# A change to a kernel

A Trainium2 kernel in Tile. Each change is traced through the code before it is run; then its result is given, and at the end why.

## The inputs

From the reference program:

~~~python
D_MODEL = 1024
BATCH = 1
SEQ = 256
DEPTH = 2
CTX_LEN = 256
GRID_W = 64
Q_BLOCK = 128
ROPE_THETA = 10000.0
NORM_EPS = 1e-6
HY_WIDTH = D_MODEL // 4
HY_SHORT = 3
HY_EMB = 33
HY_FILTER_HIDDEN = 64
HY_FAST_DECAY = 0.3
HY_SLOW_DECAY = 1.5
HY_DECAY_TARGET = 1e-2
DIFF_HEADS = 4
DIFF_WIDTH = D_MODEL // 4
DIFF_V_DIM = DIFF_WIDTH // DIFF_HEADS
DIFF_QK_DIM = DIFF_V_DIM // 2
GQA_HEAD_DIM = 64
GQA_WIDTH = D_MODEL // 2
GQA_HEADS = GQA_WIDTH // GQA_HEAD_DIM
GQA_KV_HEADS = GQA_HEADS // 4
GQA_REP = GQA_HEADS // GQA_KV_HEADS
MIX_WIDTH = HY_WIDTH + DIFF_WIDTH + GQA_WIDTH
OFF_DQ = 3 * HY_WIDTH
OFF_DK = OFF_DQ + 2 * DIFF_HEADS * DIFF_QK_DIM
OFF_DV = OFF_DK + 2 * DIFF_HEADS * DIFF_QK_DIM
OFF_GQ = OFF_DV + DIFF_WIDTH
OFF_GK = OFF_GQ + GQA_WIDTH
OFF_GV = OFF_GK + GQA_KV_HEADS * GQA_HEAD_DIM
IN_COLS = OFF_GV + GQA_KV_HEADS * GQA_HEAD_DIM
IN_SPLITS = [OFF_DQ, OFF_DK, OFF_DV, OFF_GQ, OFF_GK, OFF_GV]
D_FF = 256 * math.ceil(8 * D_MODEL / 3 / 256)
~~~

The reference program's inputs, by name, type and shape:

~~~text
x: float32 [1, 256, 1024]
c: float32 [1, 1024]
ctx: float32 [1, 256, 1024]
c_ctx: float32 [1024]
w_ada: float32 [2, 1024, 6144]
b_ada: float32 [2, 6144]
g_mix: float32 [2, 1024]
g_ffn: float32 [2, 1024]
w_in: float32 [2, 1024, 2304]
w_out: float32 [2, 1024, 1024]
hy_conv_w: float32 [2, 3, 768]
hy_conv_b: float32 [2, 768]
hy_w1: float32 [2, 33, 64]
hy_b1: float32 [2, 64]
hy_w2: float32 [2, 64, 64]
hy_b2: float32 [2, 64]
hy_w3: float32 [2, 64, 512]
hy_freq: float32 [2, 64]
hy_skip: float32 [2, 256]
diff_lq1: float32 [2, 32]
diff_lk1: float32 [2, 32]
diff_lq2: float32 [2, 32]
diff_lk2: float32 [2, 32]
diff_subln: float32 [2, 64]
gqa_qnorm: float32 [2, 64]
gqa_knorm: float32 [2, 64]
ffn_wg: float32 [1, 1024, 2816]
ffn_wu: float32 [1, 1024, 2816]
ffn_wd: float32 [1, 2816, 1024]
moe_router: float32 [1, 1024, 8]
moe_wg: float32 [1, 8, 1024, 3584]
moe_wu: float32 [1, 8, 1024, 3584]
moe_wd: float32 [1, 8, 3584, 1024]
g_final: float32 [1024]
~~~

## The kernel

This version passes the check below. Parts that the changes do not touch are left out, as marked.

~~~python
import math
from contextlib import ExitStack
import numpy as np
import concourse.bass as bass
import concourse.tile as tile
from concourse import mybir
from concourse._compat import with_exitstack
F32 = mybir.dt.float32
F32R = mybir.dt.float32r
I32 = mybir.dt.int32
AF = mybir.ActivationFunctionType
OP = mybir.AluOpType
AX = mybir.AxisListType
PSUM = bass.MemoryType.PSUM
D = 1024
KC = D // 128
SEQ = 256
DEPTH = 2
HY = 256
DFF = 2816
NE = 8
DFFE = 3584
EPS = 1e-6
DH, DQK, DV = 4, 32, 64
GH, GKV, GD = 8, 2, 64
OFF_DQ, OFF_DK, OFF_DV, OFF_GQ, OFF_GK = 768, 1024, 1280, 1536, 2048
R_CW, R_CB, R_SKIP, R_SUB, R_B1, R_B2, R_FREQ, R_GM, R_GF, R_BA = 0, 18, 24, 26, 27, 28, 29, 30, 38, 46
R_ALL = 94
MAGIC = 12582912.0
TWO_PI_HI = 6.28125
# ... lines 31 to 43 stand in the diff
    V, S, G, PE = nc.vector, nc.scalar, nc.gpsimd, nc.tensor
    def show(name, ap):
        if dbg is not None and name in dbg:
            nc.sync.dma_start(dbg[name], ap)
    def show4(name, aps):
        if dbg is not None and name in dbg:
            for t, ap in enumerate(aps):
                nc.sync.dma_start(dbg[name][:, t], ap)
    dr = ctx.enter_context(tc.tile_pool(name="spill", bufs=1, space=bass.MemoryType.DRAM))
    kq = ctx.enter_context(tc.tile_pool(name="keep", bufs=1))
    pa = ExitStack()
    kp = pa.enter_context(tc.tile_pool(name="consts", bufs=1))
    psum = pa.enter_context(tc.tile_pool(name="psum", bufs=2, space=PSUM))
    def bank(group, dt=F32):
        return psum.tile([128, 512], dt, name="ps" + group, tag=group, bufs=4 if group == "a" else 2)
    def run(g):
        for _ in g:
            pass
    def merge(*streams):
        done = [0] * len(streams)
        while True:
            left = [(done[j] / n, j) for j, (_, n) in enumerate(streams) if done[j] < n]
            if not left:
                break
            j = min(left)[1]
            next(streams[j][0], None)
            done[j] += 1
        for g, _ in streams:
# ... lines 72 to 75 left out
    def fr(ap):
        return ap.bitcast(F32)
# ... lines 78 to 84 left out
    identr = kq.tile([128, 128], F32R, name="identr")
    V.tensor_copy(identr, kc1[:, 0:128])
    nhalf = kq.tile([128, 16], F32, name="nhalf")
    V.memset(nhalf, -0.5)
    cst = kp.tile([128, KC, 32], F32, name="cst")
    V.memset(cst, 0.0)
    rT, gn, lam = [], [], []
    for i in range(DEPTH):
        rT.append(kp.tile([128, 128], F32, name=f"rT{i}"))
        ps = bank("t")
        PE.transpose(ps[:, 0:128], rows[:, i], ident)
# ... lines 96 to 100 left out
    def head_params():
        nc.sync.dma_start(vecs, I["p_vecs"].rearrange("(o l) c -> o l c", o=1).to_broadcast([128, 2, 256]))
        nc.sync.dma_start(rope, I["k_rope"].rearrange("(t p) c -> p t c", p=128))
        for i in range(DEPTH):
            V.tensor_scalar(vecs[:, i, 0:64], vecs[:, i, 0:64], -GD ** -0.5, None, op0=OP.mult)
            gn.append(vecs[:, i, 0:128].rearrange("p (a d) -> p a d", a=2))
            lam.append(kp.tile([128, 1], F32, name=f"lam{i}"))
# ... lines 108 to 116 left out
    def filters():
        with tc.tile_pool(name="flt", bufs=1) as fp:
# ... lines 119 to 132 left out
            for j in range(4):
# ... lines 134 to 136 left out
                S.activation(t[:, 0], raw, AF.Copy)
                G.tensor_sub(t[:, 1], raw, fr(t[:, 0]))
                dft.append(t)
                yield
            a = feat
            for w, r in ((w1.rearrange("k l n -> k (l n)"), R_B1), (w2, R_B2)):
                ps = bank("s")
                PE.matmul(ps[:, 0:256], w, a, start=True, stop=True)
                y = fp.tile([128, 256], F32, name="y", tag="hh")
                k = fp.tile([128, 256], F32, name="k", tag="hl")
# ... lines 147 to 149 left out
                G.tensor_scalar(k, k, MAGIC, None, op0=OP.subtract)
# ... lines 151 to 156 left out
            for i in range(DEPTH):
                o = slice(64 * i, 64 * i + 64)
                hd = []
                for t in range(2):
                    ps = bank("s")
                    PE.matmul(ps, a[o, 128 * t:128 * t + 128], w3[o], start=True, stop=True)
                    hd.append(fp.tile([128, 512], F32, name="hd", tag="hd", bufs=2))
                    V.tensor_mul(hd[t], ps, dec[:, t])
                    yield
                Hf[i] = dr.tile([128, 2, 2, 256], F32, name=f"hf{i}")
                for j in range(2):
# ... lines 168 to 173 left out
                    hh = fp.tile([128, 2, 256], F32R, name="hh", tag="hh")
                    hl = fp.tile([128, 2, 256], F32R, name="hl", tag="hl")
# ... lines 176 to 189 left out
    wp = pa.enter_context(tc.tile_pool(name="w", bufs=2))
    wk = pa.enter_context(tc.tile_pool(name="wk", bufs=2))
    up = pa.enter_context(tc.tile_pool(name="up", bufs=1))
# ... lines 193 to 196 left out
    def wload(src, a, b, raw=None):
        raw = wraw(src, a, b) if raw is None else raw
        hi = wp.tile([128, a, b], F32R, name="whi", tag="whi")
        lo = wp.tile([128, a, b], F32R, name="wlo", tag="wlo")
# ... lines 201 to 203 left out
    def rows_k(w, c0, n, k0=0, k1=KC):
        return w[128 * k0:128 * k1, c0:c0 + n].rearrange("(k p) n -> p k n", p=128)
    def mm3(ps, l, r, first, last):
        PE.matmul(ps, l[0], r[0], start=first, stop=False)
        PE.matmul(ps, l[0], r[1], start=False, stop=False)
        PE.matmul(ps, l[1], r[0], start=False, stop=last)
    held, ada_tag = {}, ["t"]
# ... lines 211 to 225 left out
    def ada_cols(i, v, r=None, *pool, hbs=(0, 1)):
        yield from ada_part(i, v, *pool, hbs=hbs)
        adp = held.pop((i, v)) if 1 in hbs else held[i, v]
        ps = bank("t")
        k0, k1 = 4 * hbs[0], 4 * hbs[-1] + 4
# ... lines 231 to 252 left out
    def ada_sum(i, v, n, then, *args):
        acc = [wk.tile([128, D], F32, name="acc", tag="aTl" if s else "aTh") for s in range(n)]
        for k in range(KC):
            for hb in range(2):
                sl = slice(512 * hb, 512 * hb + 512)
                raw = wk.tile([128, 512], F32, name="raw", tag="t2k", bufs=4)
                c0 = D * v + 512 * hb
# ... lines 260 to 269 left out
    def sum_cols(i, v, acc, ones, r=None):
        n = len(acc)
        ps = bank("t")
# ... lines 273 to 293 left out
    def load_x(s):
        xs = [wk.tile([128, D], F32, name="xn", tag="aTl" if s else "aTh") for _ in range(2)]
# ... lines 296 to 298 left out
    def normed(H, s, xs=None):
        ss = wk.tile([128, 2, 2], F32, name="ss", tag="ss", bufs=2)
        rs = wk.tile([128, 2], F32, name="rs", tag="rs", bufs=2)
        if xs is None:
            srcs = H[2 * s:2 * s + 2]
            xs = [wk.tile([128, D], F32, name="xn", tag="aTl" if s else "aTh") for _ in range(2)]
        else:
            srcs = xs
        for hb in range(2):
            for t in range(2):
                sq = wk.tile([128, 512], F32, name="sq", tag="e", bufs=5)
# ... lines 310 to 317 left out
        ps = bank("ts"[k2 % 2])
# ... lines 319 to 333 left out
        for s, xs in enumerate(xss):
            for k2 in range(KC // 2):
                modulate(s, turn_x(xs, k2), k2, col_a, col_b, uh, ul)
    def xblock(u, w, c0, n, tiles, take, pst=None, done=0):
# ... lines 338 to 340 left out
        for k0 in range(done, KC, kc):
            hi, lo = wload(rows_k(w, c0, n, k0, k0 + kc), kc, n)
# ... lines 343 to 365 left out
    def evac(dst, src):
        evac_n[0] += 1
        if evac_n[0] % 2:
            S.activation(dst, src, AF.Copy)
        else:
            V.tensor_copy(dst, src)
# ... lines 372 to 383 left out
        ps = bank("t")
        for c in range(nk):
            PE.transpose(ps[:, 128 * c:128 * c + 128], a[:, 128 * c:128 * c + 128], ident)
        at = half_of("aTh")
# ... lines 388 to 403 left out
    def mixer(i, u, streams, pools, begun, first, extra):
# ... lines 405 to 408 left out
        def take_dqk(t, ps):
# ... lines 410 to 424 left out
            for g in range(0 if isq else 2, 4):
# ... lines 426 to 428 left out
                dst = (qT if g < 2 else kT)[:, 4 * (g % 2):4 * (g % 2) + 4, 128 * t:128 * t + 128]
# ... lines 430 to 497 left out
        def head_norm(src, nh, t, j):
            sq = wk.tile([128, nh, GD], F32, name="hsq", tag="t2k", bufs=4)
            ss = wk.tile([128, nh], F32, name="hss", tag=f"hss{j}", bufs=2)
# ... lines 501 to 512 left out
        def take_gq(g):
            def take(t, ps):
                r = head_norm(ps[:, 0:256].rearrange("p (h d) -> p h d", d=GD), 4, t, 0)
                st = wk.tile([128, 4, 2, GD], F32R, name="gst", tag="e", bufs=5)
                S.activation(st[:, :, 0], r, AF.Copy)
                V.tensor_sub(st[:, :, 1], r, fr(st[:, :, 0]))
                sf = st.rearrange("p h a d -> p h (a d)")
                ps = bank("t", F32R)
                for m in range(4):
                    PE.transpose(ps[:, 128 * m:128 * m + 128], sf[:, m], identr)
                evac(qg[0][:, 4 * g:4 * g + 4, 128 * t:128 * t + 128], fr(ps).rearrange("p (m q) -> p m q", q=128))
# ... lines 524 to 552 left out
        def hy_blocks():
            for grp in (2, 1, 0):
                pst = [bank("a") for _ in range(2)]
                for k0 in (0, 4):
                    hi, lo = wload(rows_k(w, 256 * grp, 256, k0, k0 + 4), 4, 256)
# ... lines 558 to 577 left out
        qg.append(ap_.tile([128, GH, ntok], F32R, name="qg", tag="X1"))
# ... lines 579 to 649 left out
                    t = [wk.tile([128, streams, 256], F32, name="pt", tag="t2k", bufs=4) for _ in range(2)]
# ... lines 651 to 674 left out
        def diff_norm():
            on = wk.tile([128, 4, 256], F32, name="on", tag="st", bufs=1)
            for t in range(nq):
                p3 = od[:, t].rearrange("p (h d) -> p h d", d=64)
                sq = wk.tile([128, DH, 64], F32, name="dsq", tag="t2k", bufs=4)
                ss = wk.tile([128, DH], F32, name="dss", tag="dss", bufs=2)
# ... lines 681 to 702 left out
    def project(y, w, nq, gate, H):
        for hb in range(2):
            pst = [bank("a") for _ in range(nq)]
            order = (4, 6, 2, 0)
            for k0 in order:
                hi, lo = wload(rows_k(w, 512 * hb, 512, k0, k0 + 2), 2, 512)
# ... lines 709 to 722 left out
    def dense_ffn(u, gate, H, ap_):
        FT = DFF // 128
        half = FT // 2
        for fh in range(2):
            hh = ap_.tile([128, half, 512], F32R, name="hh", tag="hh")
            hl = ap_.tile([128, half, 512], F32R, name="hl", tag="hl")
            for f0 in range(0, half, 2):
                nf = min(2, half - f0)
                c0 = 128 * (fh * half + f0)
                kc = 1024 // (128 * nf)
                pst = [(bank("a"), bank("a")) for _ in range(nf)]
                for k0 in range(0, KC, kc):
                    ws = [wload(rows_k(I[n][0], c0, 128 * nf, k0, k0 + kc), kc, 128 * nf)
                          for n in ("ffn_wg", "ffn_wu")]
                    for j in range(nf):
                        cs = slice(128 * j, 128 * j + 128)
                        for ps, w in zip(pst[j], ws):
                            for k in range(kc):
                                mm3(ps, (w[0][:, k, cs], w[1][:, k, cs]), (u[0][:, k0 + k], u[1][:, k0 + k]),
                                    k0 + k == 0, k0 + k == KC - 1)
                        yield
                for j in range(nf):
                    pg, pu = pst[j]
                    sg = wk.tile([128, 512], F32, name="sg", tag="t2k", bufs=4)
                    S.activation(sg, pg, AF.Silu)
                    V.tensor_mul(sg, sg, pu)
                    S.activation(hh[:, f0 + j], sg, AF.Copy)
                    V.tensor_sub(hl[:, f0 + j], sg, fr(hh[:, f0 + j]))
            for hb in range(2):
                pst = [bank(g) for g in "stst"]
                for f0 in range(0, half, 2):
                    nf = min(2, half - f0)
                    r0 = 128 * (fh * half + f0)
                    hi, lo = wload(I["ffn_wd"][0][r0:r0 + 128 * nf, 512 * hb:512 * hb + 512]
                                   .rearrange("(k p) n -> p k n", p=128), nf, 512)
                    for t in range(4):
                        tk = slice(128 * t, 128 * t + 128)
                        for j in range(nf):
                            mm3(pst[t], (hh[:, f0 + j, tk], hl[:, f0 + j, tk]), (hi[:, j], lo[:, j]),
                                f0 + j == 0, f0 + j == half - 1)
                    yield
                for t in range(4):
                    residual(pst[t], t, hb, gate[t // 2], H)
    def new_u():
        uh = up.tile([128, KC, 512], F32R, name="uh", tag="uh")
        ul = up.tile([128, KC, 512], F32R, name="ul", tag="ul")
        return uh, ul
    def gates(i, v, n, pool):
        gts = [pool.tile([128, D], F32, name="gt", tag=f"gt{s}") for s in range(n)]
# ... lines 772 to 774 left out
    def begin():
        pst = {t: bank("a") for t in range(4)}
        def products(ts, ws):
            for t in ts:
                tk = slice(128 * t, 128 * t + 128)
                for k in range(4):
                    hi, lo = [x[:, k % 2] for x in ws[k // 2]]
                    mm3(pst[t], (u[0][:, k, tk], u[1][:, k, tk]), (hi, lo), k == 0, False)
        ET = mybir.EngineType
        with tc.tile_pool(name="start", bufs=1) as stp, tc.manual_schedule(
                engines={ET.PE, ET.Activation, ET.DVE, ET.SP}):
# ... lines 786 to 795 left out
            raws = [wraw(rows_k(I["w_in"][0], OFF_DQ, 512, k0, k0 + 2), 2, 512) for k0 in (0, 2)]
# ... lines 797 to 812 left out
    H = hp = None
    for i in range(DEPTH):
        last = i == DEPTH - 1
        n = 1 if last else 2
        u = new_u()
        if H is None:
            begun = begin()
        else:
            norm_T(cols[i, 1], cols[i, 0], *u, [normed(H, s) for s in range(2)])
        show(f"u{i}", fr(u[0]))
        with ExitStack() as mx:
            def pools(name):
                return mx.enter_context(tc.tile_pool(name=f"{name}{i}", bufs=1))
            y = mixer(i, u, n, pools, begun if i == 0 else None, ((filters(), 18),) if i == 0 else (),
                      () if last else ((ada_cols(i, 3), AP + 1),
                                       (chain(ada_cols(i, 4, R_GF), ada_part(i, 2)), 2 * AP + 1)))
        if H is None:
            hp = ctx.enter_context(tc.tile_pool(name="res", bufs=1, side="right"))
            H = []
            for j, nm in enumerate(("x", "ctx")):
                h = hp.tile([128, 2, D], F32, name="H", tag=f"H{j}")
                S.dma_start(h, I[nm].rearrange("o (t p) d -> p (o t) d", p=128))
                H += [h[:, 0], h[:, 1]]
        with tc.tile_pool(name=f"prj{i}", bufs=1) as gp:
            gt = [held.pop((i, 2))] if last else gates(i, 2, n, gp)
            run(project(y, I["w_out"][i], 2 * n, gt, H))
        show4(f"h{i}", H)
        if not last:
            u = new_u()
            norm_T(cols[i, 4], cols[i, 3], *u, [normed(H, s) for s in range(2)])
            with tc.tile_pool(name="ffn", bufs=1) as fp:
                gt = [fp.tile([128, D], F32, name="gt", tag=f"gt{s}") for s in range(n)]
                for v in (2, 5):
                    held[i + 1, v] = wk.tile([128, D], F32, name="adp", tag="adp", bufs=2)
                ones = fp.tile([128, 128], F32, name="ones")
                G.memset(ones, 1.0)
                merge((dense_ffn(u, gt, H, fp), 2 * (21 + 12)),
                      (chain(ada_sum(i, 5, 2, sum_rows, ones, gt),
                             ada_sum(i + 1, 0, 2, sum_cols, ones), ada_sum(i + 1, 1, 2, sum_cols, ones, R_GM),
                             ada_sum(i + 1, 3, 1, sum_cols, ones), ada_sum(i + 1, 4, 1, sum_cols, ones, R_GF),
                             ada_sum(i + 1, 2, 1, sum_rows, ones, [held[i + 1, 2]]),
                             ada_sum(i + 1, 5, 1, sum_rows, ones, [held[i + 1, 5]])), 7 * (2 * KC + 1)))
            show4("hffn", H)
    i = DEPTH - 1
# ... lines 857 to 862 stand in the diff
    gtf = mr.tile([128, D], F32, name="gtf")
    with tc.tile_pool(name="route", bufs=1) as rp:
        krow = rp.tile([128, 392], F32, name="krow")
        S.dma_start(krow, I["k_row"].to_broadcast([128, 392]))
        jlt = krow[:, 0:64].rearrange("p (e j) -> p e j", j=8)
        rr = krow[:, 64:128].rearrange("p (r e) -> p r e", e=8)
        ee = krow[:, 128:192].rearrange("p (r e) -> p r e", e=8)
        capr = krow[:, 192:200]
        slot = krow[:, 200:392]
        ones = rp.tile([128, 128], F32, name="ones")
# ... lines 873 to 875 left out
        rw = rp.tile([128, KC, NE], F32, name="rw")
        S.dma_start(rw, I["moe_router"][0].rearrange("(k p) e -> p k e", p=128))
        rws = rp.tile([128, KC, 2, NE], F32R, name="rws")
        V.tensor_copy(rws[:, :, 0], rw)
        V.tensor_sub(rws[:, :, 1], rw, fr(rws[:, :, 0]))
        ps = bank("t")
        for k in range(KC):
            for a in range(2):
                PE.matmul(ps[0:16, 0:256], rws[:, k].rearrange("p a e -> p (a e)"), u[a][:, k, 0:256],
                          start=(k == 0 and a == 0), stop=(k == KC - 1 and a == 1))
        lt = rp.tile([16, 256], F32, name="lt")
        V.tensor_copy(lt, ps[0:16, 0:256])
        ps = bank("t")
        for t in range(2):
            PE.transpose(ps[:, 16 * t:16 * t + 16], lt[:, 128 * t:128 * t + 128], ident[0:16, 0:16])
        lp = rp.tile([128, 2, 2, NE], F32, name="lp")
        V.tensor_copy(lp.rearrange("p t a e -> p (t a e)"), ps[:, 0:32])
        lg = rp.tile([128, 2, NE], F32, name="lg")
        V.tensor_add(lg, lp[:, :, 0], lp[:, :, 1])
        S.activation(gtf, held.pop((i, 5)), AF.Copy)
        utok = [mr.tile([128, 2, D], F32R, name="utok", tag="hA", bufs=2), hp.tile([128, 2, D], F32R, name="utok", tag="H1")]
        for a in range(2):
            for t in range(2):
                for kh in range(2):
                    ps = bank("s", F32R)
                    for k in range(4):
                        PE.transpose(ps[:, 128 * k:128 * k + 128], u[a][:, 4 * kh + k, 128 * t:128 * t + 128], identr)
                    S.activation(utok[a][:, t, 512 * kh:512 * kh + 512], fr(ps), AF.Copy)
        def place(val, n, name):
            sh = [128, n, NE, NE]
            a = val[:, :, None, :].to_broadcast(sh)
            b = val[:, :, :, None].to_broadcast(sh)
            gt1 = rp.tile(sh, F32, name=name + "_gt")
            eq1 = rp.tile(sh, F32, name=name + "_eq")
            pl = rp.tile([128, n, NE], F32, name=name + "_pl")
            V.tensor_tensor(gt1, a, b, op=OP.is_gt)
            V.tensor_tensor(eq1, a, b, op=OP.is_equal)
            V.tensor_mul(eq1, eq1, jlt[:, None].to_broadcast(sh))
# ... lines 914 to 916 left out
        mask = rp.tile([128, 2, NE], F32, name="mask")
        V.tensor_scalar(mask, place(lg, 2, "l"), 2.0, None, op0=OP.is_lt)
        lm = rp.tile([128, 2], F32, name="lm")
        V.reduce_max(lm, lg, axis=AX.X)
        ge = rp.tile([128, 2, NE], F32, name="ge")
        V.tensor_sub(ge, lg, lm[:, :, None].to_broadcast([128, 2, NE]))
# ... lines 923 to 925 left out
        V.reduce_sum(gs, ge, axis=AX.X)
        V.reciprocal(gs, gs)
        gates_e = mr.tile([128, 2, NE], F32, name="gates_e")
        V.tensor_mul(gates_e, ge, gs[:, :, None].to_broadcast([128, 2, NE]))
        pc = bank("t")
        PE.matmul(pc[:, 0:8], ones, mask[:, 0], start=True, stop=False)
        PE.matmul(pc[:, 0:8], ones, mask[:, 1], start=False, stop=True)
        PE.matmul(pc[:, 8:16], tri, mask[:, 0], start=True, stop=True)
        PE.matmul(pc[:, 16:24], ones, mask[:, 0], start=True, stop=False)
        PE.matmul(pc[:, 16:24], tri, mask[:, 1], start=False, stop=True)
        cnt = rp.tile([128, 1, NE], F32, name="cnt")
        V.tensor_copy(cnt[:, 0], pc[:, 0:8])
        pos = rp.tile([128, 2, NE], F32, name="pos")
        V.scalar_tensor_tensor(pos, mask, -1000.0, pc[:, 8:24].rearrange("p (t e) -> p t e", e=8), op0=OP.mult,
                               op1=OP.add)
        perm = rp.tile([128, NE, NE], F32, name="perm")
        V.tensor_tensor(perm, place(cnt, 1, "c")[:, 0, None, :].to_broadcast([128, NE, NE]), rr, op=OP.is_equal)
        def permuted(val, n, dst):
            sh = [128, n, NE, NE]
            tmp = rp.tile(sh, F32, name="ptmp", bufs=2)
            V.tensor_mul(tmp, val[:, :, None, :].to_broadcast(sh), perm[:, None].to_broadcast(sh))
            V.reduce_sum(dst, tmp, axis=AX.X)
        cs = rp.tile([128, 1, NE], F32, name="cs")
        permuted(cnt, 1, cs)
        ov = rp.tile([128, NE], F32, name="ov")
        V.tensor_tensor(ov, cs[:, 0], capr, op=OP.is_gt)
        ctl = rp.tile([128, 9], F32, name="ctl")
        V.reduce_sum(ctl[:, 8:9], ov, axis=AX.X)
        et = rp.tile([128, NE, NE], F32, name="et")
        V.tensor_mul(et, perm, ee)
        V.reduce_sum(ctl[:, 0:8], et, axis=AX.X)
        ctli = mr.tile([128, 9], I32, name="ctli")
        V.tensor_copy(ctli, ctl)
        posr = rp.tile([128, 2, NE], F32, name="posr")
# ... lines 960 to 966 stand in the diff
                V.tensor_scalar(pick[:, t, c0:c0 + w], slot[:, b:b + w], posr[:, t, r:r + 1], None, op0=OP.is_equal)
    show("um", fr(utok[0]))
    show("gates", gates_e)
    pa.close()
    ids = {}
    def ex(r):
        if r not in ids:
            v = nc.values_load(ctli[0:1, r:r + 1], engines=[mybir.EngineType.SP], min_val=0, max_val=NE - 1)
            ids[r] = bass.ds(v, 1)
        return ids[r]
    pm = ctx.enter_context(ExitStack())
    rawp = pm.enter_context(tc.tile_pool(name="raws", bufs=RAW))
# ... lines 979 to 993 stand in the diff
    def mload(src, a, b):
        return split_w(load_raw(src, a, b), a, b)
    def wblock(w, e, r0, nr, c0, ncol):
        src = w[0][e, r0:r0 + nr, c0:c0 + ncol]
        return src.rearrange("o (k p) n -> p (o k) n", p=128)
# ... lines 999 to 1007 stand in the diff
    def drive(rounds):
        flat = [(n, s) for n, rnd in enumerate(rounds) for s in rnd]
        raws, tiles, ahead = {}, {}, [0, 0]
        def load(upto):
            while ahead[0] < min(upto, len(flat)):
                raws[ahead[0]] = load_raw(flat[ahead[0]][1][1](), *flat[ahead[0]][1][2])
                ahead[0] += 1
        def split(rnd):
            while ahead[1] < len(flat) and flat[ahead[1]][0] <= rnd:
                s = flat[ahead[1]][1]
                load(ahead[1] + 1)
                raw = raws.pop(ahead[1])
                tiles[ahead[1]] = (raw,) + (split_w(raw, *s[2]) if s[3] else ())
                ahead[1] += 1
        load(RAW)
        first_tokens()
        split(0)
        n = 0
        with tc.manual_schedule(engines={mybir.EngineType.PE}):
            for r, rnd in enumerate(rounds):
                split(r + 1)
                for i, s in enumerate(rnd):
                    if s[3]:
                        s[3](tiles[n + i])
                for i, s in enumerate(rnd):
                    if s[4]:
                        s[4](tiles[n + i])
                    tiles.pop(n + i)
                n += len(rnd)
                load(n + RAW)
                for fn, args in due.pop(now[0], []):
                    fn(*args)
                now[0] += 1
                if r == len(rounds) - 3:
                    fin.append(Final())
            while due:
# ... lines 1044 to 1102 stand in the diff
                        cs = slice(512 * h, 512 * h + 512)
# ... lines 1104 to 1129 stand in the diff
            if j == 0:
# ... lines 1131 to 1161 stand in the diff
                    src = hB[r, fb][:, c:c + 2]
                    S.activation(s[:, 0], src, AF.Copy)
# ... lines 1164 to 1222 stand in the diff
        g = gates_r[:, t, r:r + 1]
        if not fin:
            V.scalar_tensor_tensor(sl, o, g, sl, op0=OP.mult, op1=OP.add)
        else:
            with tc.issue_after(newest[0].ins):
# ... lines 1228 to 1244 stand in the diff
                V.tensor_add(o, o, part)
            S.activation(self.sq, o, AF.Square, accum_out=self.ss[:, t, hb:hb + 1])
            (V if hb else G).tensor_mul(o, o, self.gf[:, 512 * hb:512 * hb + 512])
            if hb == 1:
                o, ss = self.o[t], self.ss[:, t]
                V.tensor_add(ss[:, 2:3], ss[:, 0:1], ss[:, 1:2])
                V.tensor_scalar(ss[:, 2:3], ss[:, 2:3], 1.0 / D, EPS, op0=OP.mult, op1=OP.add)
                G.tensor_tensor(ss[:, 2:3], ss[:, 2:3], nhalf[:, 0:1], op=OP.pow)
                if t == 0:
                    V.tensor_scalar(o, o, ss[:, 2:3], None, op0=OP.mult)
                else:
# ... lines 1256 to 1271 stand in the diff
                nc.sync.dma_start(raw, ud[a][:, 4 * kh:4 * kh + 4])
# ... lines 1273 to 1283 stand in the diff
                        wt = mload(wblock(w, es, 512 * kh, 512, 256 * fb, 256), 4, 256)
                        for j in range(2):
                            cs_ = slice(128 * j, 128 * j + 128)
                            for k in range(4):
                                kk = 4 * kh + k
                                mm3(ps[j], (wt[0][:, k, cs_], wt[1][:, k, cs_]), (uT[0][:, kk], uT[1][:, kk]),
                                    kk == 0, kk == KC - 1)
                    for j in range(2):
                        sj = sg[:, 256 * j:256 * j + 256]
                        if a == 0:
                            S.activation(sj, ps[j], AF.Silu)
                        else:
                            V.tensor_mul(sj, sj, ps[j])
                            S.activation(hh[:, j], sj, AF.Copy)
                            V.tensor_sub(hl[:, j], sj, fr(hh[:, j]))
                for j in range(2):
                    wd = mload(wblock(WD, es, 256 * fb + 128 * j, 128, 0, D), 1, D)
                    for t in range(2):
                        tk = slice(128 * t, 128 * t + 128)
                        for hb in range(2):
                            hs = slice(512 * hb, 512 * hb + 512)
                            mm3(d[t][hb], (hh[:, j, tk], hl[:, j, tk]), (wd[0][:, 0, hs], wd[1][:, 0, hs]),
                                fb == 0 and j == 0, fb == DFFE // 256 - 1 and j == 1)
            for t in range(2):
                for hb in range(2):
                    sl = acc[0][:, t, 512 * hb:512 * hb + 512]
# ... lines 1310 to 1314 left out
def constants():
# ... lines 1316 to 1326 left out
    for hd in (DQK, GD):
        m = hd // 4
# ... lines 1329 to 1346 left out
    e, j = np.meshgrid(np.arange(NE), np.arange(NE), indexing="ij")
    k["k_row"] = np.concatenate([(j < e).ravel(), e.ravel(), j.ravel(), CAPS,
# ... lines 1349 to 1351 left out
def packed(a):
    rows = np.zeros((DEPTH, 128, 128), np.float32)
    for r, n in ((R_CW, "hy_conv_w"), (R_CB, "hy_conv_b"), (R_SKIP, "hy_skip"), (R_GM, "g_mix"), (R_GF, "g_ffn"),
                 (R_BA, "b_ada")):
        v = np.asarray(a[n]).reshape(DEPTH, -1, 128)
        rows[:, r:r + v.shape[1]] = v
# ... lines 1358 to 1367 left out
def kernel(**inputs):
# ... lines 1369 to 1371 left out
    arrays, I = {}, {}
# ... lines 1373 to 1375 left out
    for n, a in data.items():
        arrays[f"in_{n}_dram"] = a
        I[n] = nc.dram_tensor(f"in_{n}_dram", a.shape, mybir.dt.from_np(a.dtype), kind="ExternalInput").ap()
    out = nc.dram_tensor("out_0_dram", (1, SEQ, D), F32, kind="ExternalOutput").ap()
# ... lines 1380 to 1383 left out
~~~

## The check

Each version is built for the chip and then run in the instruction-level simulator with its race detector on. The run must end, and the outputs must be finite and agree with the reference within bounds. A version can fail by a data race, a semaphore race, a deadlock, NaN or inf, wrong values, a read of memory that it has not written, or a refusal by the build. The simulator fills memory that was never written with NaN and refuses most reads of bytes that still belong to an earlier tile. Tile gives a tile its slot at its first write; tiles of one tag take their slots in the order in which the code first writes them, while other ready work may be reordered; a deadlock over slots is found when the kernel is built. The race detector takes semaphore waits and drains, with what follows from them, as order. Queue order serves between TensorE's matmuls and transposes, except in the row-tile case below; on another engine it does not order a compute instruction's write after an earlier compute instruction's read, whatever the distance. It also counts as data races, when nothing orders them, two engines on one PSUM bank and 32-partition quadrant, reads included; two matmuls from different row tiles of one tiling mode into one bank and quadrant; and two Pool instructions in which different Q7 cores both read or both write the same 16 partitions, the cores being counted from each operand's start partition. A wait on an engine's compute instruction covers its earlier compute instructions. Most reads of SBUF or PSUM bytes last written under another tensor's name are refused, padding included.

## Change 1, to the kernel above

~~~diff
--- before.py
+++ after.py
@@ -31,13 +31,13 @@
 TWO_PI_MID = float(np.float32(2 * math.pi - 6.28125))
 TWO_PI_LO = float(np.float32(2 * math.pi - 6.28125 - np.float64(np.float32(2 * math.pi - 6.28125))))
 PI_SAFE = 3.1415925
-CAPS = [192, 160, 128, 128, 64, 64, 64, 32]
-COLS = [(0, 0, 0, "B"), (128, 1, 0, "B"), (256, 2, 0, "B"), (384, 3, 0, "B"), (512, 0, 128, "A"), (576, 4, 0, "A"),
-        (640, 5, 0, "A"), (704, 6, 0, "A"), (768, 1, 128, "C"), (800, 7, 0, "C")]
+CAPS = [192, 160, 96, 96, 64, 64, 64, 32]
+COLS = [(0, 0, 0, "B"), (128, 1, 0, "B"), (256, 0, 128, "A"), (320, 4, 0, "A"), (384, 5, 0, "A"), (448, 6, 0, "A"),
+        (512, 1, 128, "C"), (544, 2, 0, "C"), (576, 2, 32, "C"), (608, 2, 64, "C"), (640, 3, 0, "C"), (672, 3, 32, "C"),
+        (704, 3, 64, "C"), (736, 7, 0, "C")]
 WIDE = {"B": 128, "A": 64, "C": 32}
-RAW = 11
+RAW = 14
 UPS = [(0, 1024), (1024, 1024), (2048, 1024), (3072, 512)]
-COST = {"B": 1.39, "A": 0.87, "C": 0.44}
 @with_exitstack
 def trunk(ctx: ExitStack, tc: tile.TileContext, I, out, dbg=None):
     nc = tc.nc
@@ -857,6 +857,9 @@
     u = new_u()
     norm_T(cols[i, 4], cols[i, 3], *u, [normed(H, 0)])
     ud = [dr.tile([128, KC, 256], F32, name=f"ud{a}") for a in range(2)]
+    hd = dr.tile([128, 2, D], F32, name="hd")
+    for t in range(2):
+        S.dma_start(hd[:, t], H[t])
     for a in range(2):
         S.dma_start(ud[a], fr(u[a][:, :, 0:256]))
     mr = ctx.enter_context(tc.tile_pool(name="moer", bufs=1, side="right"))
@@ -960,7 +963,7 @@
         permuted(pos, 2, posr)
         gates_r = mr.tile([128, 2, NE], F32, name="gates_r")
         permuted(gates_e, 2, gates_r)
-        pick = mr.tile([128, 2, 832], F32R, name="pick")
+        pick = mr.tile([128, 2, 768], F32R, name="pick")
         for c0, r, b, kind in COLS:
             w = WIDE[kind]
             for t in range(2):
@@ -979,15 +982,15 @@
     mp = pm.enter_context(tc.tile_pool(name="moe", bufs=1))
     mps = pm.enter_context(tc.tile_pool(name="mps", bufs=4, space=PSUM))
     def mbank(tag, dt=F32):
-        return mps.tile([128, 512], dt, name="m" + tag, tag=tag, bufs={"b": 5, "a": 2, "q": 1}[tag])
+        return mps.tile([128, 512], dt, name="m" + tag, tag=tag, bufs={"b": 3, "a": 3, "q": 2}[tag])
     def load_raw(src, a, b):
         raw = rawp.tile([128, a, b], F32, name="raw", tag="raw")
         nc.sync.dma_start(raw, src)
         return raw
     newest = [None]
     def split_w(raw, a, b):
-        hi = mp.tile([128, a, b], F32R, name="whi", tag="whi", bufs=4)
-        lo = mp.tile([128, a, b], F32R, name="wlo", tag="wlo", bufs=4)
+        hi = mp.tile([128, a, b], F32R, name="whi", tag="whi", bufs=3)
+        lo = mp.tile([128, a, b], F32R, name="wlo", tag="wlo", bufs=3)
         S.activation(hi, raw, AF.Copy)
         newest[0] = V.tensor_sub(lo, raw, fr(hi))
         return hi, lo
@@ -999,9 +1002,14 @@
     WG, WU, WD = I["moe_wg"], I["moe_wu"], I["moe_wd"]
     NF = DFFE // 128
     xs, acc = {}, []
-    colof = {(kind, r): c0 for c0, r, _, kind in COLS}
-    parts = {r: [k for k in "BAC" if (k, r) in colof] for r in range(NE)}
-    hB, hA, half = {}, {}, {}
+    units = {r: [] for r in range(NE)}
+    for c0, r, _, kind in COLS:
+        u = units[r]
+        if kind == "C" and u and u[-1][0] == "C" and len(u[-1]) == 2:
+            u[-1] += (c0,)
+        else:
+            u.append((kind, c0))
+    hB, hF, half = {}, {}, {}
     now, due = [0], {}
     def after(n, fn, *args):
         due.setdefault(now[0] + n, []).append((fn, args))
@@ -1044,59 +1052,59 @@
                 now[0] = min(due)
                 for fn, args in due.pop(now[0]):
                     fn(*args)
-    def beside(main, others):
-        mean = (sum(s[0] for s in main) + sum(s[0] for s in others)) / (len(main) + len(others))
-        out, owed, j = [], 0.0, 0
-        for n in range(0, len(main), 2):
-            rnd = main[n:n + 2]
-            owed += sum(s[0] - mean for s in rnd)
-            left = len(main) - 60 - n
-            while j < len(others) and (owed >= 0 or len(others) - j > 2 * left):
-                owed -= mean - others[j][0]
-                rnd.append(others[j])
-                j += 1
-            out.append(rnd)
+    def beside(main, others, tail):
+        out, j, n = [], 0, len(main) // 2
+        for i in range(n):
+            upto = (i + 1) * (len(others) - tail) // n
+            out.append(main[2 * i:2 * i + 2] + others[j:upto])
+            j = upto
+        while j < len(others):
+            out.append(others[j:j + 4])
+            j += 4
         return out
-    def gather(tiles):
-        c0 = colof[tiles[0]]
-        whole = tiles[0][0] != "B"
-        n = sum(WIDE[t[0]] for t in tiles)
-        for t in tiles:
-            w = WIDE[t[0]]
-            xs[t] = mp.tile([128, KC, w], F32, name="xA", tag="x" + t[0], bufs={"A": 4, "C": 2}[t[0]]) if whole else mp.tile(
-                [128, KC, 2, w], F32R, name="xB", tag="xB", bufs=4)
+    def weave(*streams):
+        out, done = [], [0] * len(streams)
+        total = [sum(map(len, g)) * (1 if i else 0.8) for i, g in enumerate(streams)]
+        while any(streams):
+            j = min((done[j] / total[j], j) for j in range(len(streams)) if streams[j])[1]
+            g = streams[j].pop(0)
+            done[j] += len(g)
+            out += g
+        return out
+    def gather(c0, n, dst):
         for k in range(KC):
             ps = mbank("b")
             for a in range(2):
-                o = ps[:, 0:n] if whole else ps[:, n * a:n * a + n]
+                o = ps[:, n * a:n * a + n] if len(dst) > 1 else ps[:, 0:n]
                 for t in range(2):
                     PE.matmul(o, utok[a][:, t, 128 * k:128 * k + 128], pick[:, t, c0:c0 + n],
-                              start=(t == 0 and not (whole and a)), stop=(t == 1 and not (whole and not a)))
-            for t in tiles:
-                w, j = WIDE[t[0]], colof[t] - c0
-                if whole:
-                    evac(xs[t][:, k], ps[:, j:j + w])
-                else:
-                    evac(xs[t][:, k], ps.rearrange("p (a s) -> p a s", a=2)[:, :, j:j + w])
-    def mm_few(o, n, x, w, first, last):
-        s = x.shape[1]
-        for h in range(128 // s):
-            PE.matmul(o[s * h:s * h + s, 0:n], x, w[:, n * h:n * h + n], start=first, stop=last,
-                      tile_position=(0, s * h), skip_group_check=True)
+                              start=(t == 0 and (len(dst) > 1 or a == 0)), stop=(t == 1 and (len(dst) > 1 or a == 1)))
+            if len(dst) > 1:
+                for j, x in enumerate(dst):
+                    evac(x[:, k], ps.rearrange("p (a s) -> p a s", a=2)[:, :, 128 * j:128 * j + 128])
+            else:
+                evac(dst[0][:, k], ps[:, 0:n])
+    def mm_few(o, n, xs_, w, first, last):
+        for j, x in enumerate(xs_):
+            s = x.shape[1]
+            for h in range(128 // s):
+                PE.matmul(o[s * h:s * h + s, n * j:n * j + n], x, w[:, n * h:n * h + n], start=first and j == 0, stop=last,
+                          tile_position=(0, s * h), skip_group_check=True)
     def products(r, dense, few, load, shape):
-        fns = [fn if any(k in parts[r] for k in ks) else None for fn, ks in ((dense, "B"), (few, "AC"))]
-        return sum(COST[k] for k in parts[r]), load, shape, *fns
+        fns = [fn if any((u[0] == "B") == (fn is dense) for u in units[r]) else None for fn in (dense, few)]
+        return r, load, shape, *fns
     def up(r, fb):
         bk = {}
         c0, width = UPS[fb]
         kn = 1024 // width
-        ring = "b" if "B" in parts[r] else "a"
+        ring = "b" if units[r][0][0] == "B" else "a"
         def step(j, k0):
             first, last = k0 == 0, k0 + kn == KC
             def dense(wt):
+                u = units[r][0]
                 if first:
-                    bk["B"] = [mbank(ring) for _ in range(width // 512)]
-                x, o = xs["B", r], bk["B"]
+                    bk[u] = [mbank(ring) for _ in range(width // 512)]
+                x, o = xs[u], bk[u]
                 for i in range(kn):
                     k = k0 + i
                     for h, oh in enumerate(o):
@@ -1104,26 +1112,27 @@
                         mm3(oh, (x[:, k, 0], x[:, k, 1]), (wt[1][:, i, cs], wt[2][:, i, cs]), first and i == 0,
                             last and i == kn - 1)
                 if last:
-                    after(0, activate, "B", r, fb, j, o)
+                    activate(u, r, fb, j, o)
             def few(wt):
-                kind = parts[r][-1]
-                if first:
-                    bk[kind] = [mbank(ring)]
-                x, o = xs[kind, r], bk[kind]
-                for i in range(kn):
-                    mm_few(o[0], width * WIDE[kind] // 128, x[:, k0 + i], wt[0][:, i], first and i == 0,
-                           last and i == kn - 1)
-                if last:
-                    after(0, activate, kind, r, fb, j, o)
+                for u in units[r]:
+                    if u[0] != "B":
+                        if first:
+                            bk[u] = [mbank(ring)]
+                        for i in range(kn):
+                            mm_few(bk[u][0], width * WIDE[u[0]] // 128, [x[:, k0 + i] for x in xs[u]], wt[0][:, i],
+                                   first and i == 0, last and i == kn - 1)
+                        if last:
+                            activate(u, r, fb, j, bk[u])
             return products(r, dense, few, lambda: wblock((WG, WU)[j], ex(r), 128 * k0, 128 * kn, c0, width),
                             (kn, width))
-        return [step(j, k0) for j in range(2) for k0 in range(0, KC, kn)]
-    def activate(kind, r, fb, j, o):
-        w = UPS[fb][1] * WIDE[kind] // 128
+        return [[step(j, k0) for j in range(2) for k0 in range(0, KC, kn)]]
+    def activate(u, r, fb, j, o):
+        w = UPS[fb][1] * WIDE[u[0]] // 128 * (len(u) - 1)
         if j == 0:
-            half[kind, r] = mp.tile([128, 1024], F32, name="sgB", tag="big", bufs=3) if kind == "B" else mp.tile(
-                [128, 512], F32, name="sgA", tag="sgA", bufs=2)
-        sg = half[kind, r]
+            n = 8 * WIDE[u[0]] * (len(u) - 1)
+            half[u] = mp.tile([128, n], F32, name="sg", tag={1024: "big", 512: "sgA", 256: "sgC"}[n],
+                              bufs=2 if n == 1024 else 3)
+        sg = half[u]
         for h, oh in enumerate(o):
             n = min(512, w - 512 * h)
             s = sg[:, 512 * h:512 * h + n]
@@ -1131,31 +1140,36 @@
                 S.activation(s, oh[:, 0:n], AF.Silu)
             else:
                 V.tensor_mul(s, s, oh[:, 0:n])
-                after(1 + h, turn, kind, r, fb, h, s)
-    def turn(kind, r, fb, h, s):
+                after(1 + h, turn, u, r, fb, h, s)
+    def turn(u, r, fb, h, s):
         q = mbank("q")
         n = s.shape[1] // 128
         for c in range(n):
             PE.transpose(q[:, 128 * c:128 * c + 128], s[:, 128 * c:128 * c + 128], ident)
-        f0, g = UPS[fb][0] // 128, 128 // WIDE[kind]
-        q4 = q[:, 0:128 * n].rearrange("p (c s) -> p c s", s=128)
-        if kind == "B":
-            if h == 0:
-                hB[r, fb] = mp.tile([128, 8, 128], F32, name="hB", tag="hB", bufs=4)
-            evac(hB[r, fb][:, 4 * h:4 * h + n], q4)
-        else:
-            if fb == 0:
-                hA[r] = mr.tile([128, NF, WIDE[kind]], F32, name="hA", tag="hA", bufs=2)
-            evac(hA[r][:, f0:f0 + g * n].rearrange("p (a c) s -> p c a s", a=g),
-                 q4.rearrange("p c (a s) -> p c a s", a=g))
+        w, m = WIDE[u[0]], len(u) - 1
+        f0, g, n = UPS[fb][0] // 128, 128 // w, n // m
+        for j in range(m):
+            q4 = q[:, 128 * n * j:128 * n * j + 128 * n].rearrange("p (c s) -> p c s", s=128)
+            if u[0] == "B":
+                if h == 0:
+                    hB[r, fb] = mp.tile([128, UPS[fb][1] // 128, 128], F32, name="hB", tag="hB" if fb < 3 else "hB3",
+                                        bufs=3 if fb < 3 else 1)
+                evac(hB[r, fb][:, 4 * h:4 * h + n], q4)
+            else:
+                if fb == 0 and j == 0:
+                    hF[u] = mr.tile([128, NF, m, w], F32, name="hF", tag="hA" if m * w == 64 else "hC",
+                                    bufs=2 if m * w == 64 else 3)
+                evac(hF[u][:, f0:f0 + g * n, j].rearrange("p (a c) s -> p c a s", a=g),
+                     q4.rearrange("p c (a s) -> p c a s", a=g))
     def down(r):
         o, cut = {}, {}
-        ring = "b" if "B" in parts[r] else "a"
+        ring = "b" if units[r][0][0] == "B" else "a"
         def step(f):
             first, last = f == 0, f == NF - 1
             def dense(wt):
+                u = units[r][0]
                 if first:
-                    o["B"] = [mbank(ring) for _ in range(2)]
+                    o[u] = [mbank(ring) for _ in range(2)]
                 fb, c = divmod(f, 8)
                 if f % 2 == 0:
                     s = mp.tile([128, 2, 2, 128], F32R, name="stB", tag="stB", bufs=2)
@@ -1164,59 +1178,69 @@
                     V.tensor_sub(s[:, 1], src, fr(s[:, 0]))
                     cut[0] = s
                 s = cut[0]
-                for h, oh in enumerate(o["B"]):
+                for h, oh in enumerate(o[u]):
                     cs = slice(512 * h, 512 * h + 512)
                     mm3(oh, (s[:, 0, f % 2], s[:, 1, f % 2]), (wt[1][:, 0, cs], wt[2][:, 0, cs]), first, last)
-                if last and parts[r] == ["B"]:
-                    after(0, finish, r, o)
+                if last:
+                    take(u, o[u])
             def few(wt):
-                kind = parts[r][-1]
-                if first:
-                    o[kind] = [mbank(ring)]
-                mm_few(o[kind][0], 8 * WIDE[kind], hA[r][:, f], wt[0][:, 0], first, last)
+                for u in units[r]:
+                    if u[0] != "B":
+                        if first:
+                            o[u] = [mbank(ring)]
+                        mm_few(o[u][0], 8 * WIDE[u[0]], [hF[u][:, f, j] for j in range(len(u) - 1)], wt[0][:, 0],
+                               first, last)
+                        if last:
+                            take(u, o[u])
                 if last:
-                    after(0, finish, r, o)
+                    after(0, finish, r)
             return products(r, dense, few, lambda: wblock(WD, ex(r), 128 * f, 128, 0, D), (1, D))
-        return [step(f) for f in range(NF)]
-    def finish(r, o):
-        ys, pt = {}, {}
-        for kind in parts[r]:
-            ys[kind] = []
-            for ob in o[kind]:
-                n = min(512, 8 * WIDE[kind])
-                y = mp.tile([128, 2, 512], F32R, name="y" + kind, tag="big", bufs=3)[:, :, 0:n]
-                S.activation(y[:, 0], ob[:, 0:n], AF.Copy)
-                V.tensor_sub(y[:, 1], ob[:, 0:n], fr(y[:, 0]))
-                ys[kind].append(y)
-            c0, w = colof[kind, r], WIDE[kind]
-            if kind == "B":
-                pds = [pick[:, t, c0:c0 + 128] for t in range(2)]
-            else:
-                g = 128 // w
-                pd = mp.tile([128, 2, g, w], F32R, name="pd", tag="pt")
-                G.tensor_copy(pd, fr(pick[:, :, None, c0:c0 + w]).to_broadcast([128, 2, g, w]))
-                pds = [pd[:, t].rearrange("p a s -> p (a s)") for t in range(2)]
-            q = mbank("q", F32R)
-            for t in range(2):
-                PE.transpose(q[:, 128 * t:128 * t + 128], pds[t], identr)
-            p = mp.tile([128, 2, 128], F32R, name="pt" + kind, tag="pt" + kind)
-            evac(p, fr(q[:, 0:256]).rearrange("p (t s) -> p t s", s=128))
-            pt[kind] = p
-        n = 256 if "C" in parts[r] else 512
+        return [[step(f) for f in range(NF)]]
+    ys = {}
+    def take(u, o):
+        ys[u] = []
+        n = min(512, 8 * WIDE[u[0]] * (len(u) - 1))
+        for ob in o:
+            tag = "big" if u[0] == "B" else "yA" if n == 512 else "yC"
+            y = mp.tile([128, 2, n], F32R, name="y" + u[0], tag=tag, bufs=1 if tag == "yA" else 2)
+            S.activation(y[:, 0], ob[:, 0:n], AF.Copy)
+            V.tensor_sub(y[:, 1], ob[:, 0:n], fr(y[:, 0]))
+            ys[u].append(y)
+    def finish(r):
+        pt = {}
+        for u in units[r]:
+            w = WIDE[u[0]]
+            for j, c0 in enumerate(u[1:]):
+                if u[0] == "B":
+                    pds = [pick[:, t, c0:c0 + 128] for t in range(2)]
+                else:
+                    g = 128 // w
+                    pd = mp.tile([128, 2, g, w], F32R, name="pd", tag="pt")
+                    G.tensor_copy(pd, fr(pick[:, :, None, c0:c0 + w]).to_broadcast([128, 2, g, w]))
+                    pds = [pd[:, t].rearrange("p a s -> p (a s)") for t in range(2)]
+                q = mbank("q", F32R)
+                for t in range(2):
+                    PE.transpose(q[:, 128 * t:128 * t + 128], pds[t], identr)
+                p = mp.tile([128, 2, 128], F32R, name="pt" + u[0], tag="ptF", bufs=6)
+                evac(p, fr(q[:, 0:256]).rearrange("p (t s) -> p t s", s=128))
+                pt[u, j] = p
+        n = 256 if any(u[0] == "C" for u in units[r]) else 512
         for j, (c0, t) in enumerate((c0, t) for c0 in range(0, D, n) for t in range(2)):
-            after(1 + j, scatter, r, t, c0, n, ys, pt)
+            after(1 + j // 2, scatter, r, t, c0, n, pt)
     fin = []
-    def scatter(r, t, c0, n, ys, pt):
+    def scatter(r, t, c0, n, pt):
         o = mbank("q")[:, 0:n]
         ops = []
-        for kind in parts[r]:
-            w = WIDE[kind]
-            for a in range(2):
-                if kind == "B":
-                    ops.append((pt[kind][:, t], ys[kind][c0 // 512][:, a, c0 % 512:c0 % 512 + n]))
-                else:
-                    q, i = divmod(c0, 8 * w)
-                    ops.append((pt[kind][w * q:w * q + w, t], ys[kind][0][w * q:w * q + w, a, i:i + n]))
+        for u in units[r]:
+            w = WIDE[u[0]]
+            for j in range(len(u) - 1):
+                for a in range(2):
+                    if u[0] == "B":
+                        ops.append((pt[u, j][:, t], ys[u][c0 // 512][:, a, c0 % 512:c0 % 512 + n]))
+                    else:
+                        q, i = divmod(c0, 8 * w)
+                        i += 8 * w * j
+                        ops.append((pt[u, j][w * q:w * q + w, t], ys[u][0][w * q:w * q + w, a, i:i + n]))
         for j, (l, m) in enumerate(ops):
             PE.matmul(o, l, m, start=(j == 0), stop=(j == len(ops) - 1))
         sl = acc[0][:, t, c0:c0 + n]
@@ -1228,17 +1252,21 @@
                 V.scalar_tensor_tensor(sl, o, g, gtf[:, c0:c0 + n], op0=OP.mult, op1=OP.mult)
                 fin[0].add(t, c0 // 512, sl)
     def whole(r):
-        return [s for fb in range(len(UPS)) for s in up(r, fb)] + down(r)
+        return [g for fb in range(len(UPS)) for g in up(r, fb)] + down(r)
+    def flat(groups):
+        return [s for g in groups for s in g]
     class Final:
         def __init__(self):
-            self.gf = mp.tile([128, D], F32, name="gf", tag="xB", bufs=4)
+            self.gf = mp.tile([128, D], F32, name="gf", tag="xB")
             nc.sync.dma_start(self.gf, I["g_final"].rearrange("(o d) -> o d", o=1).to_broadcast([128, D]))
-            self.o = [mp.tile([128, D], F32, name="fo", tag="xB", bufs=4) for _ in range(2)]
-            self.sq = mp.tile([128, 512], F32, name="fsq", tag="sgA", bufs=2)
-            self.ss = mp.tile([128, 2, 3], F32, name="fss", tag="pt")
+            fo = hp.tile([128, 2, D], F32, name="fo", tag="H0")
+            nc.sync.dma_start(fo, hd)
+            self.o = [fo[:, t] for t in range(2)]
+            self.sq = mp.tile([128, 512], F32, name="fsq", tag="sgA", bufs=3)
+            self.ss = mp.tile([128, 2, 3], F32, name="fss", tag="fss")
             for t in range(2):
-                G.tensor_mul(self.o[t], acc[0][:, t], gtf)
-                G.tensor_add(self.o[t], self.o[t], H[t])
+                G.tensor_mul(acc[0][:, t], acc[0][:, t], gtf)
+                G.tensor_add(self.o[t], self.o[t], acc[0][:, t])
         def add(self, t, hb, part=None):
             o = self.o[t][:, 512 * hb:512 * hb + 512]
             if part is not None:
@@ -1256,16 +1284,23 @@
                     S.activation(o, o, AF.Copy, scale=ss[:, 2:3])
                 nc.sync.dma_start(out[0, 128 * t:128 * t + 128], o)
     def first_tokens():
-        gather([("B", 0), ("B", 1)])
-        gather([k for k in colof if k[0] != "B"])
-        gather([("B", 2), ("B", 3)])
+        xB = [mp.tile([128, KC, 2, 128], F32R, name="xB", tag="xB"),
+              hp.tile([128, KC, 2, 128], F32R, name="xB", tag="H0")]
+        gather(0, 256, xB)
+        xF = mp.tile([128, KC, 512], F32, name="xF", tag="xF")
+        gather(256, 512, [xF])
+        for r in range(NE):
+            for u in units[r]:
+                w = WIDE[u[0]]
+                xs[u] = xB[u[1] // 128] if u[0] == "B" else [xF[:, :, c0 - 256:c0 - 256 + w] for c0 in u[1:]]
         acc.append(hp.tile([128, 2, D], F32, name="acc", tag="H1"))
         G.memset(acc[0], 0.0)
-    drive(beside([s for r in range(4) for s in whole(r)], [s for r in range(4, 8) for s in whole(r)]))
+    drive(beside(flat(whole(1) + whole(0)), weave(whole(7), whole(2) + whole(3)) + flat(whole(4) + whole(5) + whole(6)),
+                 20))
     flag = nc.values_load(ctli[0:1, 8:9], min_val=0, max_val=NE)
     with tc.If(flag > 0):
         G.memset(acc[0], 0.0)
-        uT = [mp.tile([128, KC, 256], F32R, name=f"uT{a}", tag="xB", bufs=4) for a in range(2)]
+        uT = [mp.tile([128, KC, 256], F32R, name=f"uT{a}", tag=("xB", "xF")[a]) for a in range(2)]
         for a in range(2):
             for kh in range(2):
                 raw = rawp.tile([128, 4, 256], F32, name="raw", tag="raw")
@@ -1273,11 +1308,11 @@
                 S.activation(uT[a][:, 4 * kh:4 * kh + 4], raw, AF.Copy)
         for e in range(NE):
             es = slice(e, e + 1)
-            d = [[mbank("b") for _ in range(2)] for _ in range(2)]
+            d = [[mbank("b"), mbank("ba"[t])] for t in range(2)]
             for fb in range(DFFE // 256):
-                hh = mp.tile([128, 2, 256], F32R, name="hh", tag="big", bufs=3)
-                hl = mp.tile([128, 2, 256], F32R, name="hl", tag="big", bufs=3)
-                sg = mp.tile([128, 512], F32, name="sgf", tag="sgA", bufs=2)
+                hh = mp.tile([128, 2, 256], F32R, name="hh", tag="big", bufs=2)
+                hl = mp.tile([128, 2, 256], F32R, name="hl", tag="big", bufs=2)
+                sg = mp.tile([128, 512], F32, name="sgf", tag="sgA", bufs=3)
                 for a, w in enumerate((WG, WU)):
                     ps = [mbank("a")[:, 0:256] for _ in range(2)]
                     for kh in range(2):
~~~

### Trace

1. Hunks in order.
   - CAPS, COLS and RAW: 14 column blocks, 768 columns; COST removed.
   - DRAM tile `hd` [128,2,D], written from `H[t]`.
   - `pick` 832→768. PSUM rings become b3/a3/q2. `whi`/`wlo` go from 4 slots to 3.
   - `units` replaces `colof`/`parts`. `beside` is rewritten and `weave` is new.
   - `gather` and `mm_few` take lists. `products` returns `r` in place of a cost.
   - `up`, `activate`, `turn`, `down`, `take`, `finish` and `scatter` are keyed by unit, with tags `sgC`, `hB3`, `hC`, `yA`, `yC`, `ptF`.
   - `Final` puts `fo` in tag H0 from `hd`. `first_tokens` uses `xB`, H0 and `xF`. The fallback takes new tags for `uT` and `d`.

2. Tables. The last block is 736+32=768, equal to `pick`. Slot bases: rank 0 covers 128+64=192, rank 1 128+32=160, ranks 2 and 3 reach 64+32=96. All are inside `slot` (192 wide) and match CAPS. Units: r1 = B128, C512; r2 = (C,544,576), (C,608); r3 = (C,640,672), (C,704); r7 = (C,736). The outer `u` is rebound, but its printed reads come earlier and the fallback reads `ud`.

3. PSUM count: 3+3+2=8 banks of 2 KiB. Full, not exceeded.

4. Are three `whi` slots a deadlock? `split(r + 1)` is written before round r's products, so four tiles (two dense steps per round) are asked for. The fourth waits for round r's first tile, whose readers on PE need only tiles already written and stand earlier in PE order. This is a stall, not a cycle.

5. Raws. Main is 2·84=168 steps (56 up, 28 down each), so n=84 rounds. Others are 6·84=504, 484 of them beside, at most 6 per round: up to 8 steps a round, then five tail rounds. Two rounds can want 16 raws against 14. Raw n+14 waits for raw n, which round r releases; round r needs only its own eight, which wait on rounds already done. Closed.

6. `gather`. `gather(0, 256, xB)`: bank halves hi/lo, each its own group; the second start clears bits after the first group ended. `gather(256, 512, [xF])`: one group of four matmuls, start at t=a=0, stop at t=a=1. `xF[:, k]` is 512 wide. Ranks map to `xB[u[1] // 128]`: 0 and 1.

7. `mm_few` for a C pair. Width 1024: n=256, s=32, h=0..3; j=1 writes columns 256..511 with `start=first and j == 0`. By the Trainium skill's PSUM page, `first_mm` clears the bank in the quadrants written, and a later matmul without it overwrites where the bit is clear. j=0 covers all four quadrants before j=1, so the pair is right. Width 512 gives n=128, columns 128..255. Each unit has its own bank.

8. `turn` for the pair: s has 512 columns, four transposes, n=2 per j, g=4, eight f-chunks `(a c)` with a=h. Weight column 256h+128c is chunk 2h+c, which matches. At fb=3, n//m=1, f0=24, chunks 24..27. `hB3` holds four chunks; `divmod(f, 8)` gives c=0..3. All bytes are written before they are read: the earliest f=24 of an expert comes 25 steps after its fb=3 group ends, over four rounds, and `turn` is issued one round later.

9. Ring `b`: r1 needs two B banks and one C bank, all three slots. The next j waits for `activate` on S or V, which needs no later PE work if `sg` has a slot. `big` (2): r1's last step is round 41, with y0 and y1 held. Scatters come in rounds 42..45, and y0 ends after 43. Rank 0's first `sg` is written at round 45. No cycle.

10. Other slots.
   - `whole(2) + whole(3)` is one stream, so r2 comes whole before r3's groups; with the 0.8 factor in `weave`, the two downs of r7 and r3 end at indices 223 and 251, rounds 38 and 43.
   - `yC` (2): the first is held to the end of round 42, r1 takes at 41, the last at 43. Fits.
   - `ptF` (6): at most 1+2+3=6.
   - `hC` (3): r1, r7 and r2, then r3 after r2's down.
   - `hA` (2): rank 0 from about round 51 beside r4, r5 and r6 in turn. Two live.
   - `yA` (1): r0 at 83, scattered by 85; r6 at 88.
   - `sgA` and `sgC` (3): one for main and at most two for others, as `turn` follows within a round.

11. H0. `H[t]` goes to `hd` through a DMA that Tile orders; H0 (8192 bytes) then takes rank 1's x, also 8·2·128·4=8192. Rank 1 runs first, so `fo` at round 86 finds it free. Does `Final` read H? No: `nc.sync.dma_start(fo, hd)`. Remaining scatters after 86 are only r6's, with n=512, so `c0 // 512` holds. In the fallback, lines 1310 to 1314 are left out; if they build another `Final`, it reloads `hd`.

12. `scatter`: for C, n=256, q=c0//256, i=256j; lhsT and rhs share partitions 32q. For B, `ys[u][c0 // 512]` at c0%512. Shapes agree.

13. Space of the expert phase in bytes. mp: whi/wlo 24576, xB 8192, xF 16384, hB 14336, big 8192, sgA 6144, sgC 3072, yA 4096, yC 4096, stB 4096, pt 1024, ptF 6144, fss 32 = 100384. raws 57344. hp 16384. mr: gtf 4096, pick 6144, hA 16384, hC 10752, small ones 192 = 37568. Sum 211680. The Trainium skill's SBUF page leaves about 208 KiB, about 212,800, so about 1,100 remain for `kq`: identr 512, nhalf 64, and an identity of 512 if that is all, leaving a few tens. The lines that declare `kc1` are left out, so this is open but not shown to fail. Growth over the passing code is about 6 KiB.

14. Fallback: `d` takes three `b` and one `a`, leaving two `a` banks for `ps`; the second pair waits for Silu. `hh` and `hl` fill `big`. `uT` 8192 fits both tags.

15. No printed line gives a race, a cycle or a wrong index. The riskiest new access is `fo` in H0 over rank 1's x, closed by `whole(1) + whole(0)` and the reload from `hd`. The remaining doubt is the SBUF total of step 13, which would be a build refusal. The forecast is a pass.

Verdict before the run: it passes the check (chance of passing: 73 in 100).

### Result

The version passed the check. It also gave the right result on a Trainium2 chip.

## Why change 1 passed

A near version deadlocked:

~~~text
DeadlockException: Deadlock detected!
Tile yA_16263 (needed by I-16264, InstActivation from kernel.py::1206) is waiting for a slot of tag 'yA' (without tag= or offset=, a tile's tag is its name) of pool 'moe' (bufs=1); all of that tag's slots are held by yA_16197.
If the tiles on a line above must be live at the same time, raise bufs= for their tag or give some of them another tag.
  line 1415, in kernel: with tile.TileContext(nc) as tc:
~~~

From that version to this one:

~~~diff
--- before.py
+++ after.py
@@ -1089,5 +1089,5 @@
             s = x.shape[1]
             for h in range(128 // s):
-                PE.matmul(o[s * h:s * h + s, n * j:n * j + n], x, w[:, n * h:n * h + n], start=first, stop=last,
+                PE.matmul(o[s * h:s * h + s, n * j:n * j + n], x, w[:, n * h:n * h + n], start=first and j == 0, stop=last,
                           tile_position=(0, s * h), skip_group_check=True)
     def products(r, dense, few, load, shape):
@@ -1227,5 +1227,5 @@
         n = 256 if any(u[0] == "C" for u in units[r]) else 512
         for j, (c0, t) in enumerate((c0, t) for c0 in range(0, D, n) for t in range(2)):
-            after(1 + j * n // 512, scatter, r, t, c0, n, pt)
+            after(1 + j // 2, scatter, r, t, c0, n, pt)
     fin = []
     def scatter(r, t, c0, n, pt):
@@ -1297,5 +1297,5 @@
         G.memset(acc[0], 0.0)
     drive(beside(flat(whole(1) + whole(0)), weave(whole(7), whole(2) + whole(3)) + flat(whole(4) + whole(5) + whole(6)),
-                 8))
+                 20))
     flag = nc.values_load(ctli[0:1, 8:9], min_val=0, max_val=NE)
     with tc.If(flag > 0):
~~~

The tightest place is `yA`, with `bufs=1`. Only PE is under `tc.manual_schedule`, so scatters run there in code order. Here `whole(0)` ends in round 83, and `after(1 + j // 2, scatter, ...)` puts its four scatters in rounds 84, 84, 85 and 85. With tail 20, rank 6 takes its `yA` in round 88 and scatters from 89: every reader of the old tile precedes any reader of the new one.

In the near version a tail of 8 ends rank 6 in round 85, and `after(1 + j * n // 512, ...)` with n=512 spreads rank 0 over rounds 84 to 87. Rank 6's first scatter, in 86, waits for its `yA`; that waits for the slot rank 0 holds; rank 0's last scatter, in 87, stands behind the round-86 matmul on PE. That closes the cycle. The message names `yA_16263` waiting and `yA_16197` holding; that these are ranks 6 and 0 is likely, from the round counts.

By the code, either line alone would break this cycle (not run). The rule is the code's PE order plus one slot, and the message confirms the slot. The third differing line, `start=first and j == 0`, concerns values: by the Trainium skill's PSUM page a second start clears the first column block's bits, so its first partial sum is overwritten (not run apart).

The trace in hindsight. The forecast was right. Step 10 decided it: "`yA` (1): r0 at 83, scattered by 85; r6 at 88" recounts correctly and is what separates the two versions. It did not name PE order as the way to a cycle, nor list the C pairs of ranks 2 and 3, which also have n=512 and use `yA`; they are taken by rounds 20 and 43 at the latest, far from rank 0. Step 15 named `fo` as riskiest instead. Step 13's total, 211680, recounts, and its doubt about `kq`, which rested on left-out lines, is settled by the build. Step 11's remark on lines 1310 to 1314 was conditional.

To carry over. When a change moves work between rounds of a manually ordered engine and a tag has one slot, check that the old tile's last reader precedes the new tile's first reader in that engine's order, not merely that the slot is eventually free.
